# Two-layer attention and gated-MLP block with split-precision matrix products

A Trainium2 kernel in raw Bass, and a series of changes to it. Each change is traced through the code, then its result is given.

The kernel runs an even layer (eight attention heads beside a gated MLP) and an odd layer (sixteen heads) over 256 rows of width 1024, with residual additions and normalisation. `plan()` cuts the weight matrices into quarters and groups of PSUM banks. Weights arrive in three `w_raw` slots; the scalar engine rounds each quarter into `w_hi`, the vector engine puts the remainder into `w_lo`, and the tensor engine multiplies both parts. `steps()` gives one ordered list that the scalar and vector engines walk, each acting only on the steps it has a branch for, while counting semaphores order the engines against each other. For the first head set, the query and key banks are scaled by `rstd_rows` into `tanh`, copied as high parts into `q_stack` or `k_twice`, and their remainders stored separately.

## The inputs

The reference program's inputs, by name, type and shape:

~~~text
x: float32 [1, 256, 1024]
norm_g: float32 [2, 1024]
final_norm_g: float32 [1024]
ab_w_in: float32 [1, 1024, 3584]
ab_w_out: float32 [1, 1024, 1024]
gmlp_ln_g: float32 [1, 512]
gmlp_ln_b: float32 [1, 512]
gmlp_w_s: float32 [1, 4, 128, 128]
gmlp_b_s: float32 [1, 4, 128]
c_w_in: float32 [1, 1024, 4096]
c_w_out: float32 [1, 1024, 1024]
~~~

## The kernel

This version passes the check below. Parts that the changes do not touch are left out, as marked.

~~~python
import math
from contextlib import ExitStack
import concourse.bass as bass
from concourse import mybir
from concourse.alu_op_type import AluOpType as ALU
P = 128
SEQ = 256
TILES = SEQ // P
D = 1024
CHUNKS = D // P
BLOCK = 512
HALF_CHUNKS = CHUNKS // 2
HEAD = 64
EVEN_HEADS = 8
ODD_HEADS = 16
HEADS_OF_SET = 8
GROUPS = 4
EPS = 1e-6
SCALE = HEAD ** -0.5
MASKED = -1e30
GELU_C = math.sqrt(2.0 / math.pi)
GELU_A = 0.044715
RAW_SLOTS = 3
SPLIT_SLOTS = 9
SOON, AHEAD, RATE, MOST_TURNS, LAG = 4, 13, 2.0, 5.0, 2
LAST_ROUND = {2: 6, 3: 7, 4: 9, 5: 9, 6: 9, 7: 9, 8: 11, 9: 13, 10: 14, 11: 15, 12: 15, 13: 17, 14: 18, 15: 19, 16: 20,
              17: 21, 18: 22, 19: 23, 20: 25, 21: 26, 22: 28, 23: 30}
LAGS = {4: 0, 5: 0, 6: 0, 7: 0, 8: 1, 9: 1, 10: 1, 11: 1, 12: 4, 13: 4, 14: 1, 15: 1}
HEADS_AT = (
    ((10, 14, 19, 23),
     (7, 9, 10, 12, 14, 17, 19, 21),
     (3, 3, 6, 9, 10, 12, 13, 17)),
    ((9, 13, 15, 20),
     (5, 7, 9, 10, 13, 14, 15, 18),
     (3, 4, 6, 7, 10, 10, 13, 14)),
    ((8, 11, 14, 21),
     (4, 5, 8, 9, 11, 12, 14, 17),
     (3, 3, 4, 4, 9, 9, 13, 14)),
)
EVEN_AT = (
    (8, ("gelu_inner", 3)), (9, ("gelu_outer", 3)), (10, ("layer_norm", 0)), (13, ("layer_norm", 1)),
    (20, ("mix", 0)), (26, ("mix", 1)), (24, ("gating", 0)), (29, ("y_pair", 0)), (29, ("y_pair", 1)),
    (25, ("gelu_inner", 5)), (27, ("gelu_outer", 5)), (27, ("mix_u", 0)), (30, ("mix_u", 1)),
    (37, ("gating", 1)), (43, ("y_pair", 2)), (44, ("y_pair", 3)),
)
NORM_AT = (
    (-13, ("residual", 0, 0)), (-10, ("residual", 0, 1)), (-6, ("scale", 0)), (-3, ("hidden", 0)),
    (-2, ("residual", 1, 0)), (4, ("residual", 1, 1)), (5, ("scale", 1)), (12, ("hidden", 1)),
)
ODD_AT = (
    (1, ("gating", 2)), (4, ("y_pair", 4)), (7, ("y_pair", 5)), (19, ("gating", 3)), (21, ("y_pair", 6)),
    (22, ("y_pair", 7)),
)
END_AT = (
    (12, ("residual", 2, 0)), (11, ("residual", 2, 1)), (7, ("scale", 2)), (9, ("residual", 3, 0)),
)
ROWS_AT, WINDOWS_AT = (3, -1)
WARM = 9
def plan():
    halves, groups, items = [], [], []
    def whole(matrix, column, kind, place):
        g = len(groups)
        groups.append((kind, place))
        for part in range(2):
            h = len(halves)
            halves.append((matrix, part * HALF_CHUNKS, column))
            items.extend((g, h, q, None) for q in range(2))
    def output(matrix, parts):
        g = len(groups)
        groups.extend([("residual", 0), ("residual", 1)])
        for part in parts:
            h = len(halves)
            halves.extend((matrix, part * HALF_CHUNKS, c * BLOCK) for c in range(2))
            for tile in range(TILES):
                items.extend((g + tile, h + c, q, c) for c in range(2) for q in range(2))
    u, v, ga, q, k, vv, gb = (i * BLOCK for i in range(7))
    whole("even_in", vv, "value", 0)
    whole("even_in", k, "key", 0)
    whole("even_in", q, "query", 0)
    whole("even_in", v, "gelu", 1)
    whole("even_in", gb, "gate", 1)
    whole("even_in", u, "gelu", 0)
    whole("even_in", ga, "gate", 0)
    output("even_out", (1, 0))
    g, h = len(groups), len(halves)
    groups.extend([("value_tile", 0), ("value_tile", 1)])
    halves.extend(("odd_in", part * HALF_CHUNKS, 2 * D + c * BLOCK) for c in range(2) for part in range(2))
    for tile in range(TILES):
        items.extend((g + tile, h + i, q, i // 2) for i in range(4) for q in range(2))
    for c in range(2):
        whole("odd_in", c * BLOCK, "query", c)
        whole("odd_in", D + c * BLOCK, "key", c)
    for c in range(2):
        whole("odd_in", 3 * D + c * BLOCK, "gate", c)
    output("odd_out", (0, 1))
    return halves, groups, items
HALVES, GROUPS_OF_BANKS, ITEMS = plan()
FIRST_ODD = GROUPS_OF_BANKS.index(("value_tile", 0))
LAST_ITEM_OF_GROUP = {item[0]: n for n, item in enumerate(ITEMS)}
LAST_ITEM_OF_QUARTER = {2 * item[1] + item[2]: n for n, item in enumerate(ITEMS)}
VALUE_KINDS = ("value", "value_tile")
SPLIT_KINDS = ("query", "key")
def steps():
# ... lines 104 to 116 left out
    def at(position, *what):
        extra.setdefault(position, []).extend(what)
    def heads(heads_set, start):
        for stage, places in zip(("values", "transpose", "scores"), HEADS_AT[heads_set]):
            for n, place in enumerate(places):
                at(start + place, (stage, heads_set * len(places) + n))
# ... lines 123 to 133 left out
    for place, step in ODD_AT:
        at(2 * first_item[16] + place, step)
    end = 2 * len(ITEMS)
    for place, step in END_AT:
        at(end - place, step)
    first_use = {}
    for n, item in enumerate(ITEMS):
        first_use.setdefault(2 * item[1] + item[2], n)
    freed, turns, rounded = {}, 0.0, []
    for n, item in enumerate(ITEMS):
        if n >= 2:
            turns = min(turns + (RATE if item[3] is None else RATE / 2), MOST_TURNS)
        for half in range(2):
            while half == 0 and n >= 2 and split < 2 * len(HALVES):
                soon = first_use[split] <= n + SOON
                if split > LAST_ROUND.get(n, split):
                    break
                before = split - SPLIT_SLOTS
                if before >= 0 and freed.get(before, n) > n - 1:
                    break
                if not soon and (turns < 1.0 or first_use[split] > n + AHEAD):
                    break
                if split == 6:
                    out.append(("squares", 0))
                out.append(("round", split))
                rounded.append(split)
                split += 1
                turns = max(turns - 1.0, -1.0)
            lag = LAGS.get(n, LAG)
            while rounded and (len(rounded) > lag or first_use[rounded[0]] <= n + 1):
                out.append(("rest", rounded.pop(0)))
            out.extend(extra.pop(2 * n + half, ()))
            out.append(("product", n, half))
        if LAST_ITEM_OF_QUARTER[2 * item[1] + item[2]] == n:
            freed[2 * item[1] + item[2]] = n
        g = item[0]
        if LAST_ITEM_OF_GROUP[g] == n and GROUPS_OF_BANKS[g][0] not in ("gelu", "residual"):
            if g in (1, 2):
                out.append(("scale_heads", g))
                if g == 1:
                    out += [("round", split), ("rest", split)]
                    split += 1
                else:
                    out.append(("rest", rounded.pop(0)))
            out.append(("evacuate", g))
            if GROUPS_OF_BANKS[g][0] == "value":
                out.append(("rows_copy", 0))
    assert not extra, extra
    out.extend([("residual", 3, 1), ("scale", 3)])
    return out
def count_of_kind(kinds, group):
    return sum(k in kinds for k, _ in GROUPS_OF_BANKS[: group + 1])
def build(nc, x, x_turned, final_norm_g, ab_w_in, ab_w_out, gmlp_ln_g, gmlp_ln_b, gmlp_w_s, gmlp_b_s,
          c_w_in, c_w_out, out):
    fp32 = mybir.dt.float32
    fp32r = mybir.dt.float32r
    int32 = mybir.dt.int32
    ACT = mybir.ActivationFunctionType
    matrices = {"even_in": ab_w_in[0], "even_out": ab_w_out[0], "odd_in": c_w_in[0], "odd_out": c_w_out[0]}
# ... lines 193 to 195 left out
    N_HEADS = EVEN_HEADS + ODD_HEADS
    ctx = ExitStack()
    with ctx:
        def sb(name, shape, dtype=fp32):
            return ctx.enter_context(nc.sbuf_tensor(name, shape, dtype))
        def sem(name):
            return ctx.enter_context(nc.semaphore(name))
# ... lines 203 to 250 left out
        rel4 = gate[:, 0, 0, 0:2 * P].bitcast(int32)
        rel16 = gate[:, 0, 0, 2 * P:4 * P].bitcast(int32)
        rel_i = gate[:, 1, 0, 0:2 * P].bitcast(int32)
        n_held = gate[:, 1, 1, 0:2 * P]
        part_a = gate[:, 0, 1, 0:2 * P]
        part_b = gate[:, 0, 1, 2 * P:4 * P]
        in_window = gate[:, 1, 1, 2 * P:4 * P]
        banks = [ctx.enter_context(nc.psum_tensor(f"products{i}", [P, BLOCK], fp32)) for i in range(4)]
        score_banks = [ctx.enter_context(nc.psum_tensor(f"scores{i}", [P, BLOCK], fp32)) for i in range(2)]
        turn_bank = ctx.enter_context(nc.psum_tensor("turned", [P, BLOCK], fp32))
        value_bank = ctx.enter_context(nc.psum_tensor("attended", [P, BLOCK], fp32))
        w_loaded = [sem(f"w_loaded{i}") for i in range(RAW_SLOTS)]
        x_loaded = [sem(f"x_loaded{i}") for i in range(TILES)]
        gains_kept = sem("gains_kept")
        xT_loaded = [sem(f"xT_loaded{i}") for i in range(5)]
        xT_hi, xT_lo = sem("xT_hi"), sem("xT_lo")
        first_hi, first_lo = sem("first_hi"), sem("first_lo")
        first_squares = sem("first_squares")
        rstd_parts = sem("rstd_parts")
        ones_ready = sem("ones_ready")
        rows_turned, rows_ready = sem("rows_turned"), sem("rows_ready")
        heads_scaled = sem("heads_scaled")
        final_gain_loaded = sem("final_gain_loaded")
        ws_loaded, ln_loaded, bias_loaded = sem("ws_loaded"), sem("ln_loaded"), sem("bias_loaded")
        stored = sem("stored")
        hi_ready, lo_ready = sem("hi_ready"), sem("lo_ready")
        products_done = sem("products_done")
        act_emptied, dve_emptied = sem("act_emptied"), sem("dve_emptied")
        heads_high, heads_low = sem("heads_high"), sem("heads_low")
        low_cleared = sem("low_cleared")
        keys_twice = [sem(f"keys_twice{i}") for i in range(2)]
# ... lines 282 to 299 left out
        y_turned, y_hi, y_lo = sem("y_turned"), sem("y_hi"), sem("y_lo")
        def pair(group):
            return banks[2 * (group % 2)], banks[2 * (group % 2) + 1]
        def wait_emptied(engine, group):
            if GROUPS_OF_BANKS[group][0] in VALUE_KINDS:
                engine.wait_ge(act_emptied, count_of_kind(VALUE_KINDS, group))
            elif GROUPS_OF_BANKS[group][0] in SPLIT_KINDS:
                engine.wait_ge(heads_low, 2 * count_of_kind(SPLIT_KINDS, group))
            elif GROUPS_OF_BANKS[group][0] == "residual":
                engine.wait_ge(added, 2 * count_of_kind(("residual",), group))
            else:
                engine.wait_ge(dve_emptied, count_of_kind(("gate", "gelu"), group))
        def dve_emptied_before(group):
            return count_of_kind(("gate", "gelu"), group - 1)
        def tanh_writes_before(group):
            return TILES * dve_emptied_before(group)
        def value_column(head):
            return HEAD * (head if head < EVEN_HEADS else head - EVEN_HEADS)
        def rows_of(side):
            return slice(side * HEAD, (side + 1) * HEAD)
        def split_source(group):
            return (tanh[:, 0, :], tanh[:, 1, :]) if set_of_heads(group) == 0 else pair(group)
        def set_of_heads(group):
            return count_of_kind(SPLIT_KINDS, group - 1) // 2
        def heads_of(bank, side):
            return slice(4 * bank + side, 4 * bank + side + 3, 2)
        def y_place(n):
            first = (4, 6, 0, 2)[n] if n < HALF_CHUNKS else 2 * (n - HALF_CHUNKS)
            return first, (turn_bank if n in (1, 3, 7) else value_bank)
        block = ctx.enter_context(nc.Block())
        @block.sync
        def _(sp):
            for n, (matrix, chunk, column) in enumerate(HALVES):
# ... lines 333 to 342 left out
                if n == 1:
                    sp.dma_start(w_raw[:, 1, 0:2], rows[:, 0:2]).then_inc(w_first[2], 16)
                    sp.dma_start(xT[:, 6:8], rest_of_x[:, 6:8]).then_inc(xT_loaded[4], 16)
                    sp.dma_start(w_raw[:, 1, 2:4], rows[:, 2:4]).then_inc(w_loaded[1], 16)
                    continue
# ... lines 348 to 363 left out
        def _(pool):
# ... lines 365 to 367 left out
            nc.gpsimd.memset(mask_even[:], 0.0).then_inc(const_pool, 1)
            pool.wait_ge(const_pool, 1)
            nc.gpsimd.affine_select(out=ident[:], in_=ident[:], compare_op=ALU.not_equal, fill=1.0,
                                    base=0, pattern=[[-1, P]], channel_multiplier=1)
# ... lines 372 to 375 left out
            nc.gpsimd.memset(in_window, 1.0).then_inc(iota_ready, 1)
            pool.wait_ge(iota_ready, 1)
            nc.gpsimd.affine_select(out=in_window, in_=in_window, compare_op=ALU.is_ge, fill=0.0, base=0,
                                    pattern=[[1, 2 * P]], channel_multiplier=-1).then_inc(iota_ready, 1)
            def root_of_squares(n):
                first, second = sumsq[:, n, 0:1], sumsq[:, n, 1:2]
                nth = n - TILES
                pool.wait_ge(squares, 2 * nth + 1)
                nc.gpsimd.tensor_scalar(first, first, EPS, None, ALU.add).then_inc(with_eps, 1)
                pool.wait_ge(squares, 2 * nth + 2)
                pool.wait_ge(with_eps, 2 * nth + 1)
                nc.gpsimd.tensor_tensor(first, first, second, ALU.add).then_inc(with_eps, 1)
                pool.wait_ge(with_eps, 2 * nth + 2)
                nc.gpsimd.tensor_tensor(rstd[:, n:n + 1], first, power[:], ALU.pow).then_inc(rstd_ready, 1)
            def first_root():
                pool.wait_ge(first_squares, TILES)
                nc.gpsimd.tensor_scalar(mean_square[:], mean_square[:], EPS, None, ALU.add).then_inc(rstd_parts, 1)
                pool.wait_ge(rstd_parts, 1)
                nc.gpsimd.tensor_tensor(rstd[:, 0:TILES], mean_square[:], power[:].to_broadcast([P, TILES]),
                                        ALU.pow).then_inc(rstd_parts, 1)
                pool.wait_ge(rstd_parts, 2)
                nc.gpsimd.tensor_scalar(half_rstd[:], rstd[:, 0:TILES], 0.5, None, ALU.mult).then_inc(rstd_parts, 1)
                nc.gpsimd.tensor_scalar(gelu_rstd[:], rstd[:, 0:TILES], math.sqrt(GELU_C * GELU_A), None, ALU.mult)
                nc.gpsimd.tensor_scalar(ln_eps[:], mean_square[:], 4 * EPS, None, ALU.mult)
                pool.wait_ge(rstd_parts, 3)
                nc.gpsimd.tensor_tensor(quarter_rstd2[:], half_rstd[:], half_rstd[:], ALU.mult).then_inc(rstd_parts, 1)
            pool.wait_ge(xT_loaded[0], 16)
            nc.gpsimd.tensor_copy(gain_of[:], first_gain).then_inc(gains_kept, 1)
            def second_copy(heads_set, i):
                to = k_twice[heads_set]
                pool.wait_ge(heads_high, 4 * heads_set + (2 if heads_set else 0) + i + 1)
                for side in range(2):
                    nc.gpsimd.tensor_copy(to[rows_of(1 - side), heads_of(i, side), :],
                                          to[rows_of(side), heads_of(i, side), :].bitcast(fp32)
                                          ).then_inc(keys_twice[i], 1)
                    pool.wait_ge(keys_twice[i], 2 * heads_set + side + 1)
            first_root()
            nc.gpsimd.memset(k_low[:].bitcast(fp32), 0.0).then_inc(low_cleared, 1)
            pool.wait_ge(ws_loaded, 16)
            nc.gpsimd.affine_select(out=wsT, in_=wsT, compare_op=ALU.is_ge, fill=0.0, base=0,
                                    pattern=[[0, GROUPS], [1, P]], channel_multiplier=-1).then_inc(ws_masked, 1)
            pool.wait_ge(mask_built, 1)
            nc.gpsimd.affine_select(out=mask_odd[:], in_=mask_odd[:], compare_op=ALU.is_ge, fill=MASKED,
                                    base=P, pattern=[[-1, 2 * P]], channel_multiplier=1).then_inc(mask_built, 1)
            for i in range(2):
                pool.wait_ge(mask_built, 2)
                second_copy(0, i)
            for t in range(TILES):
                pool.wait_ge(stats2, t + 1)
                nc.gpsimd.tensor_tensor(meanvar[:, t, 1:2], meanvar[:, t, 1:2], ln_eps[:, t:t + 1],
                                        ALU.add).then_inc(ln_plus, 1)
                pool.wait_ge(ln_plus, 2 * t + 1)
                nc.gpsimd.tensor_tensor(rstd[:, 6 + t:7 + t], meanvar[:, t, 1:2], power[:],
                                        ALU.pow).then_inc(ln_plus, 1)
            root_of_squares(2)
            root_of_squares(3)
            for group in (1, 2):
                for i in range(2):
                    second_copy(group, i)
            pool.wait_ge(gated, 3)
            pool.dma_start(gain, final_norm_g[None, :].partition_broadcast(P)).then_inc(final_gain_loaded, 16)
            root_of_squares(4)
            root_of_squares(5)
        @block.scalar
        def _(act):
            nc.scalar.dma_start(first_x, x_turned[:, 0:2 * CHUNKS + SEQ]).then_inc(xT_loaded[0], 16)
            nc.scalar.dma_start(xT[:, 1:2], rest_of_x[:, 1:2]).then_inc(xT_loaded[1], 16)
            nc.scalar.dma_start(xT[:, 2:4], rest_of_x[:, 2:4]).then_inc(xT_loaded[2], 16)
            nc.scalar.dma_start(xT[:, 4:6], rest_of_x[:, 4:6]).then_inc(xT_loaded[3], 16)
            act.wait_ge(const_pool, 1)
            nc.scalar.activation(rstd[:, 0:1], power[:], ACT.Tanh)
            def square_sum(n, c):
                t = n % TILES
                nc.scalar.activation(tanh[:, t, :], h[:, t, c * BLOCK:(c + 1) * BLOCK], ACT.Square,
                                     scale=D ** -0.5, accum_out=sumsq[:, n, c:c + 1]).then_inc(squares, 1)
            def hidden_high(t):
                act.wait_ge(gains_kept, 1)
                for i, bank in enumerate((score_banks, (turn_bank, value_bank))[t]):
                    act.wait_ge(hidden_turned, 2 * t + i + 1)
                    for c in range(4):
                        gain_col = CHUNKS + 4 * i + c
                        last = nc.scalar.mul(hnT_hi[:, 4 * i + c, t * P:(t + 1) * P], bank[:, c * P:(c + 1) * P],
                                             gain_of[:, gain_col:gain_col + 1])
                    last.then_inc(hidden_hi, 1)
            for step in order:
                what, n = step[0], step[1]
                if what == "turned_x":
                    act.wait_ge(xT_loaded[0], 16)
                    act.wait_ge(xT_loaded[(0, 1, 2, 2, 3, 3, 4, 4)[n]], 16)
                    nc.scalar.mul(hnT_hi[:, n, :], xT[:, n, :] if n else xT_0,
                                  first_gain[:, n:n + 1]).then_inc(xT_hi, 1)
                elif what == "squares":
                    whole = tanh[:].rearrange("p t c -> p (t c)")
                    for t in range(TILES):
                        act.wait_ge(x_loaded[t], 16)
                        if t:
                            act.wait_ge(first_squares, t)
                        nc.scalar.activation(whole, h[:, t, :], ACT.Square, scale=D ** -0.5,
                                             accum_out=mean_square[:, t:t + 1]).then_inc(first_squares, 1)
                elif what == "first_round":
                    act.wait_ge((w_first[0], w_first[1], w_first[3], w_loaded[0])[n], 16)
                    nc.scalar.copy(w_hi[:, n // 2, n % 2, :], w_raw[:, 0, n, :]).then_inc((first_hi, hi_ready)[n % 2], 1)
                elif what == "rows_copy":
                    act.wait_ge(rows_turned, 1)
                    nc.scalar.copy(rstd_rows[:], turn_bank[:, 0:SEQ]).then_inc(rows_ready, 1)
                elif what == "round":
                    half, quarter = n // 2, n % 2
                    if n == 2:
                        act.wait_ge(w_first[2], 16)
                    else:
                        act.wait_ge(w_loaded[half % RAW_SLOTS], 16 * (half // RAW_SLOTS + 1))
                    if n >= SPLIT_SLOTS:
                        act.wait_ge(products_done, LAST_ITEM_OF_QUARTER[n - SPLIT_SLOTS] + 1)
                    part = slice(2 * quarter, 2 * quarter + 2)
                    nc.scalar.copy(w_hi[:, n % SPLIT_SLOTS, :, :],
                                   w_raw[:, half % RAW_SLOTS, part, :]).then_inc(hi_ready, 1)
                elif what == "evacuate":
                    kind, place = GROUPS_OF_BANKS[n]
                    act.wait_ge(products_done, LAST_ITEM_OF_GROUP[n] + 1)
                    if kind in SPLIT_KINDS:
                        to = (q_stack if kind == "query" else k_twice)[set_of_heads(n)]
                        for i, bank in enumerate(split_source(n)):
                            if set_of_heads(n) == 0:
                                act.wait_ge(heads_scaled, 2 * count_of_kind(SPLIT_KINDS, n - 1) + i + 1)
                            for side in range(2):
                                rows = rows_of(side)
                                last = nc.scalar.copy(to[rows, heads_of(i, side), :],
                                                      bank[rows, :].rearrange("p (a b) -> p a b", b=SEQ))
                            last.then_inc(heads_high, 1)
                    elif kind == "value":
                        act.wait_ge(rstd_parts, 2)
                        for t, bank in enumerate(pair(n)):
                            last = nc.scalar.mul(v[:, t, 0:BLOCK], bank[:], rstd[:, t:t + 1])
# ... lines 509 to 513 left out
                    elif kind == "gate":
                        if dve_emptied_before(n):
                            act.wait_ge(dve_emptied, dve_emptied_before(n))
                        for t, bank in enumerate(pair(n)):
                            half = half_rstd[:, t:t + 1] if n < FIRST_ODD else 0.5
                            if t == 0 and n < FIRST_ODD:
                                act.wait_ge(rstd_parts, 4)
                            nc.scalar.activation(tanh[:, t, :], bank[:], ACT.Tanh, scale=half).then_inc(tanh_ready, 1)
                elif what == "gelu_inner":
                    act.wait_ge(products_done, LAST_ITEM_OF_GROUP[n] + 1)
                    if dve_emptied_before(n):
                        act.wait_ge(dve_emptied, dve_emptied_before(n))
                    act.wait_ge(rstd_parts, 4)
                    for t, bank in enumerate(pair(n)):
                        nc.scalar.activation(y[:, t, 0:BLOCK], bank[:], ACT.Square,
                                             scale=gelu_rstd[:, t:t + 1]).then_inc(squared, 1)
                elif what == "gelu_outer":
                    first = TILES * sum(k == "gelu" for k, _ in GROUPS_OF_BANKS[:n])
                    for t in range(TILES):
                        act.wait_ge(inner_ready, first + t + 1)
                        nc.scalar.activation(tanh[:, t, :], y[:, t, 0:BLOCK], ACT.Tanh,
                                             scale=rstd[:, t:t + 1]).then_inc(tanh_ready, 1)
                elif what == "scores":
                    act.wait_ge(masked, n + 1)
                    for t, (a, b) in enumerate(((0, P), (P, 3 * P))):
                        last = nc.scalar.activation(probs[:, n % 2, a:b], probs[:, n % 2, a:b], ACT.Exp,
# ... lines 540 to 542 left out
                elif what == "transpose":
                    act.wait_ge(probs_turned, n + 1)
                    if n >= 2:
                        act.wait_ge(values_done, n // 2)
                    nc.scalar.copy(probsT[:, n % 2, :], turn_bank[:, 0:3 * P]).then_inc(probsT_ready, 1)
                elif what == "y_pair":
                    act.wait_ge(y_turned, n + 1)
                    chunk, bank = y_place(n)
                    nc.scalar.copy(yT_hi[:, chunk:chunk + 2, :],
                                   bank[:].rearrange("p (a b) -> p a b", b=SEQ)).then_inc(y_hi, 1)
                elif what == "residual":
                    act.wait_ge(added, 2 * n + step[2] + 1)
                    if n or step[2]:
                        act.wait_ge(squares, 2 * n + step[2])
                    square_sum(n + 2, step[2])
                elif what == "hidden":
                    hidden_high(n)
                elif what == "scale" and n >= 2:
                    act.wait_ge(rstd_ready, n + 1)
                    act.wait_ge(with_gain, n - 1)
                    cols = hn[:, n % TILES, BLOCK:D]
                    nc.scalar.mul(cols, cols, rstd[:, n + 2:n + 3]).then_inc(final_act, 1)
        @block.vector
        def _(dve):
            def chain(instruction, semaphore, value):
                instruction.then_inc(semaphore, 1)
                dve.wait_ge(semaphore, value)
# ... lines 570 to 582 left out
            def scale_tile(n, times):
# ... lines 584 to 594 left out
                for c in range(times):
                    cols = slice(c * BLOCK, (c + 1) * BLOCK)
                    nc.vector.tensor_scalar(hn[:, t, cols], source[:, t, cols], rstd[:, n:n + 1], None,
                                            ALU.mult).then_inc(scaled, 1)
            def hidden_low(t):
                dve.wait_ge(gains_kept, 1)
                for i, bank in enumerate((score_banks, (turn_bank, value_bank))[t]):
                    dve.wait_ge(hidden_hi, 2 * t + i + 1)
                    for c in range(4):
                        gain_col = CHUNKS + 4 * i + c
                        place = (slice(None), 4 * i + c, slice(t * P, (t + 1) * P))
                        last = nc.vector.scalar_tensor_tensor(
                            out=hnT_lo[place], in0=bank[:, c * P:(c + 1) * P], scalar=gain_of[:, gain_col:gain_col + 1],
                            in1=hnT_hi[place].bitcast(fp32), op0=ALU.mult, op1=ALU.subtract)
                    last.then_inc(hidden_ready, 1)
            for step in order:
                what, n = step[0], step[1]
                if what == "rest":
                    half, quarter = n // 2, n % 2
                    dve.wait_ge(hi_ready, n + 1)
                    part = slice(2 * quarter, 2 * quarter + 2)
                    nc.vector.tensor_tensor(w_lo[:, n % SPLIT_SLOTS, :, :], w_raw[:, half % RAW_SLOTS, part, :],
                                            w_hi[:, n % SPLIT_SLOTS, :, :].bitcast(fp32),
                                            ALU.subtract).then_inc(lo_ready, 1)
                elif what == "first_rest":
                    dve.wait_ge((first_hi, hi_ready)[n % 2], n // 2 + 1)
                    nc.vector.tensor_tensor(w_lo[:, n // 2, n % 2, :], w_raw[:, 0, n, :],
                                            w_hi[:, n // 2, n % 2, :].bitcast(fp32),
                                            ALU.subtract).then_inc((first_lo, lo_ready)[n % 2], 1)
                elif what == "turned_x":
                    dve.wait_ge(xT_hi, n + 1)
                    nc.vector.scalar_tensor_tensor(
                        out=hnT_lo[:, n, :], in0=xT[:, n, :] if n else xT_0, scalar=first_gain[:, n:n + 1],
                        in1=hnT_hi[:, n, :].bitcast(fp32), op0=ALU.mult, op1=ALU.subtract).then_inc(xT_lo, 1)
                elif what == "scale_heads":
                    banks_before = 2 * count_of_kind(SPLIT_KINDS, n - 1)
                    dve.wait_ge(products_done, LAST_ITEM_OF_GROUP[n] + 1)
                    dve.wait_ge(rows_ready, 1)
                    if banks_before:
                        dve.wait_ge(heads_high, banks_before)
                        dve.wait_ge(heads_low, banks_before)
                    for i, bank in enumerate(pair(n)):
                        nc.vector.tensor_tensor(
                            tanh[:, i, :].rearrange("p (a b) -> p a b", b=SEQ),
                            bank[:].rearrange("p (a b) -> p a b", b=SEQ),
                            rstd_rows[:].unsqueeze(1).to_broadcast([P, 2, SEQ]), ALU.mult).then_inc(heads_scaled, 1)
                elif what == "evacuate" and GROUPS_OF_BANKS[n][0] in SPLIT_KINDS:
                    heads_set = set_of_heads(n)
                    banks_before = 2 * count_of_kind(SPLIT_KINDS, n - 1)
                    if GROUPS_OF_BANKS[n][0] == "key":
                        dve.wait_ge(low_cleared, 1)
                        if heads_set:
                            dve.wait_ge(scores_done, HEADS_OF_SET * heads_set)
                    for i, bank in enumerate(split_source(n)):
                        dve.wait_ge(heads_high, banks_before + i + 1)
                        for side in range(2):
                            rows, those = rows_of(side), heads_of(i, side)
                            if GROUPS_OF_BANKS[n][0] == "query":
                                high = q_stack[heads_set][rows, those, :]
                                to = q_stack[heads_set][rows_of(1 - side), those, :]
                            else:
                                high = k_twice[heads_set][rows, those, :]
                                to = k_low[rows, those, :]
                            last = nc.vector.tensor_tensor(to, bank[rows, :].rearrange("p (a b) -> p a b", b=SEQ),
                                                           high.bitcast(fp32), ALU.subtract)
                        last.then_inc(heads_low, 1)
                elif what == "evacuate" and GROUPS_OF_BANKS[n][0] == "gate":
                    for t, bank in enumerate(pair(n)):
# ... lines 663 to 684 left out
                elif what == "layer_norm":
# ... lines 686 to 691 left out
                    nc.vector.scalar_tensor_tensor(out=vt, in0=vt, scalar=meanvar[:, n, 0:1], in1=ln_g,
                                                   op0=ALU.subtract, op1=ALU.mult).then_inc(centred, 1)
                    dve.wait_ge(centred, n + 1)
                    dve.wait_ge(ln_plus, 2 * n + 2)
                    nc.vector.scalar_tensor_tensor(out=vt, in0=vt, scalar=rstd[:, 6 + n:7 + n], in1=ln_b,
                                                   op0=ALU.mult, op1=ALU.add).then_inc(v_normed, 1)
                elif what == "mix_u":
                    dve.wait_ge(mix_done, n + 1)
# ... lines 700 to 741 left out
                elif what == "values":
# ... lines 743 to 746 left out
                    nc.vector.tensor_tensor(
                        y[:, :, column:column + 2 * HEAD].rearrange("p t (a d) -> p a t d", a=2),
                        value_bank[:, 0:4 * HEAD].rearrange("p (a t d) -> p a t d", a=2, t=TILES),
                        rden[:, pair_of, :].unsqueeze(3).to_broadcast([P, 2, TILES, HEAD]),
                        ALU.mult).then_inc(attended, 1)
                elif what == "y_pair":
                    chunk, bank = y_place(n)
# ... lines 754 to 772 left out
            def turn(to, of):
                return nc.tensor.matmul(to, of, ident[:], is_transpose=True, start=True, stop=True)
            def hidden_turn(t):
                for i, bank in enumerate((score_banks, (turn_bank, value_bank))[t]):
                    pe.wait_ge(scaled, 2 * t + i + 1)
                    for c in range(4):
                        last = turn(bank[:, c * P:(c + 1) * P], hn[:, t, (4 * i + c) * P:(4 * i + c + 1) * P])
                    last.then_inc(hidden_turned, 1)
# ... lines 781 to 935 left out
_NAMES = ("x", "x_turned", "final_norm_g", "ab_w_in", "ab_w_out", "gmlp_ln_g", "gmlp_ln_b", "gmlp_w_s",
          "gmlp_b_s", "c_w_in", "c_w_out")
def kernel(**inputs):
# ... lines 939 to 948 left out
    for name in _NAMES:
        a = np.ascontiguousarray(laid[name])
        arrays[f"in_{name}"] = a
        args.append(nc.dram_tensor(f"in_{name}", a.shape, mybir.dt.from_np(a.dtype), kind="ExternalInput").ap())
    out = nc.dram_tensor("out_0", (1, SEQ, D), mybir.dt.float32, kind="ExternalOutput").ap()
# ... lines 954 to 957 left out
~~~

## The check

Each version is built for the chip and then run in the instruction-level simulator with its race detector on. The run must end, and the outputs must be finite and agree with the reference within bounds. A version can fail by a data race (a PSUM bank conflict among them), a semaphore race, a deadlock, NaN or inf, wrong values, a read of memory that it has not written, or a refusal by the build. The simulator fills memory that was never written with NaN and refuses most reads of bytes that still belong to an earlier tile.

## Change 1, to the kernel above

~~~diff
--- before.py
+++ after.py
@@ -23,9 +23,6 @@
 RAW_SLOTS = 3
 SPLIT_SLOTS = 9
 SOON, AHEAD, RATE, MOST_TURNS, LAG = 4, 13, 2.0, 5.0, 2
-LAST_ROUND = {2: 6, 3: 7, 4: 9, 5: 9, 6: 9, 7: 9, 8: 11, 9: 13, 10: 14, 11: 15, 12: 15, 13: 17, 14: 18, 15: 19, 16: 20,
-              17: 21, 18: 22, 19: 23, 20: 25, 21: 26, 22: 28, 23: 30}
-LAGS = {4: 0, 5: 0, 6: 0, 7: 0, 8: 1, 9: 1, 10: 1, 11: 1, 12: 4, 13: 4, 14: 1, 15: 1}
 HEADS_AT = (
     ((10, 14, 19, 23),
      (7, 9, 10, 12, 14, 17, 19, 21),
@@ -75,8 +72,8 @@
                 items.extend((g + tile, h + c, q, c) for c in range(2) for q in range(2))
     u, v, ga, q, k, vv, gb = (i * BLOCK for i in range(7))
     whole("even_in", vv, "value", 0)
+    whole("even_in", q, "query", 0)
     whole("even_in", k, "key", 0)
-    whole("even_in", q, "query", 0)
     whole("even_in", v, "gelu", 1)
     whole("even_in", gb, "gate", 1)
     whole("even_in", u, "gelu", 0)
@@ -146,8 +143,6 @@
         for half in range(2):
             while half == 0 and n >= 2 and split < 2 * len(HALVES):
                 soon = first_use[split] <= n + SOON
-                if split > LAST_ROUND.get(n, split):
-                    break
                 before = split - SPLIT_SLOTS
                 if before >= 0 and freed.get(before, n) > n - 1:
                     break
@@ -159,7 +154,7 @@
                 rounded.append(split)
                 split += 1
                 turns = max(turns - 1.0, -1.0)
-            lag = LAGS.get(n, LAG)
+            lag = LAG + {12: 2, 13: 2, 14: 2, 15: 1}.get(n, 0)
             while rounded and (len(rounded) > lag or first_use[rounded[0]] <= n + 1):
                 out.append(("rest", rounded.pop(0)))
             out.extend(extra.pop(2 * n + half, ()))
@@ -168,13 +163,6 @@
             freed[2 * item[1] + item[2]] = n
         g = item[0]
         if LAST_ITEM_OF_GROUP[g] == n and GROUPS_OF_BANKS[g][0] not in ("gelu", "residual"):
-            if g in (1, 2):
-                out.append(("scale_heads", g))
-                if g == 1:
-                    out += [("round", split), ("rest", split)]
-                    split += 1
-                else:
-                    out.append(("rest", rounded.pop(0)))
             out.append(("evacuate", g))
             if GROUPS_OF_BANKS[g][0] == "value":
                 out.append(("rows_copy", 0))
@@ -403,7 +391,7 @@
             nc.gpsimd.tensor_copy(gain_of[:], first_gain).then_inc(gains_kept, 1)
             def second_copy(heads_set, i):
                 to = k_twice[heads_set]
-                pool.wait_ge(heads_high, 4 * heads_set + (2 if heads_set else 0) + i + 1)
+                pool.wait_ge(heads_high, 4 * heads_set + 2 + i + 1)
                 for side in range(2):
                     nc.gpsimd.tensor_copy(to[rows_of(1 - side), heads_of(i, side), :],
                                           to[rows_of(side), heads_of(i, side), :].bitcast(fp32)
@@ -641,6 +629,17 @@
                 elif what == "evacuate" and GROUPS_OF_BANKS[n][0] in SPLIT_KINDS:
                     heads_set = set_of_heads(n)
                     banks_before = 2 * count_of_kind(SPLIT_KINDS, n - 1)
+                    if heads_set == 0:
+                        dve.wait_ge(products_done, LAST_ITEM_OF_GROUP[n] + 1)
+                        dve.wait_ge(rows_ready, 1)
+                        if banks_before:
+                            dve.wait_ge(heads_high, banks_before)
+                            dve.wait_ge(heads_low, banks_before)
+                        for i, bank in enumerate(pair(n)):
+                            nc.vector.tensor_tensor(
+                                tanh[:, i, :].rearrange("p (a b) -> p a b", b=SEQ),
+                                bank[:].rearrange("p (a b) -> p a b", b=SEQ),
+                                rstd_rows[:].unsqueeze(1).to_broadcast([P, 2, SEQ]), ALU.mult).then_inc(heads_scaled, 1)
                     if GROUPS_OF_BANKS[n][0] == "key":
                         dve.wait_ge(low_cleared, 1)
                         if heads_set:
~~~

The change puts the query block before the key block, drops the `LAST_ROUND` and `LAGS` tables, moves the `scale_heads` work into the vector engine's evacuation, and changes `second_copy`'s wait value. Two things are to be checked: whether `second_copy`'s value of `heads_high` is reached only after the key rows it copies are written, and whether the scalar and vector evacuations can each meet the other's waits on `heads_scaled` and `heads_high`.

`plan()` now numbers the groups value 0, query 1, key 2; the later sets have query and key at 11, 12 and 13, 14. The scalar engine adds two to `heads_high` per split group, one per bank, so the first query gives 1 and 2 and the first key 3 and 4. `4 * heads_set + 2 + i + 1` is 3 + i, 7 + i and 11 + i. Each is the increment on the second of key bank i's two copies, so the rows are written.

In `evacuate`, for set 0, the vector engine waits for `products_done` and `rows_ready`, scales both banks, and only then waits on its own group's `heads_high`. `rows_copy` precedes group 1 in the list. For query, `heads_scaled` reaches 1 and 2, then `heads_high` 1 and 2. For key, `heads_high` 2 and `heads_low` 2 guard the overwrite of `tanh`, then `heads_scaled` reaches 3 and 4. No circle closes.

The append of `scale_heads` is deleted, so each bank of set 0 is scaled once. `freed.get(before, n) > n - 1` still holds each round behind its slot's last product.

Verdict: it passes the check.

Result: the version passed the check.

## Change 2, to the kernel above

~~~diff
--- before.py
+++ after.py
@@ -460,10 +460,11 @@
             for step in order:
                 what, n = step[0], step[1]
                 if what == "turned_x":
+                    if n < 2:
+                        continue
                     act.wait_ge(xT_loaded[0], 16)
-                    act.wait_ge(xT_loaded[(0, 1, 2, 2, 3, 3, 4, 4)[n]], 16)
-                    nc.scalar.mul(hnT_hi[:, n, :], xT[:, n, :] if n else xT_0,
-                                  first_gain[:, n:n + 1]).then_inc(xT_hi, 1)
+                    act.wait_ge(xT_loaded[(2, 2, 3, 3, 4, 4)[n - 2]], 16)
+                    nc.scalar.mul(hnT_hi[:, n, :], xT[:, n, :], first_gain[:, n:n + 1]).then_inc(xT_hi, 1)
                 elif what == "squares":
                     whole = tanh[:].rearrange("p t c -> p (t c)")
                     for t in range(TILES):
~~~

The change makes the scalar engine skip the first two `turned_x` steps, so that its remaining ones scale only chunks 2 to 7 into `hnT_hi`. Two things are to be checked: whether chunks 0 and 1 of `hnT_hi` are written before anything reads them, and whether every wait on `xT_hi`, the vector engine's `n + 1` included, is reached by the increments that remain and stands for the chunk it guards.

The scalar engine's `turned_x` steps 0 and 1 wrote chunks 0 and 1 of `hnT_hi`; both now run `continue`. `hidden_high` also writes these chunks, but behind `hidden_turned`, which follows `scaled` after a residual. The vector engine keeps all eight `turned_x` steps and reads `in1=hnT_hi[:, n, :].bitcast(fp32)` in each, chunk 0 included. No writer stands in front of that first read.

Its guard is `dve.wait_ge(xT_hi, n + 1)`, which is 1 at n = 0. The first increment of `xT_hi` now comes from chunk 2, whose waits are `xT_loaded[0]` and `xT_loaded[2]`, both counted by loads that the scalar engine itself starts. The value 1 therefore means that chunk 2 is finished. The vector engine passes the wait and reads chunk 0, which nothing has written.

A second fault lies behind it. Six increments remain, while steps 6 and 7 ask for 7 and 8, so those waits are never met. The vector engine reaches step 0 before step 6, so the read of unwritten `hnT_hi` is met first.

Verdict: it reads memory that it has not written, or goes out of bounds.

Result: the version read memory that it had not written, or went out of bounds.

~~~text
RuntimeError: Attempt to read data for sbuf tensor hnT_hi (id: 13) accessed memory that's uninitialized
~~~

## Change 3, on top of change 1

~~~diff
--- before.py
+++ after.py
@@ -72,8 +72,8 @@
                 items.extend((g + tile, h + c, q, c) for c in range(2) for q in range(2))
     u, v, ga, q, k, vv, gb = (i * BLOCK for i in range(7))
     whole("even_in", vv, "value", 0)
+    whole("even_in", k, "key", 0)
     whole("even_in", q, "query", 0)
-    whole("even_in", k, "key", 0)
     whole("even_in", v, "gelu", 1)
     whole("even_in", gb, "gate", 1)
     whole("even_in", u, "gelu", 0)
@@ -614,18 +614,6 @@
                     nc.vector.scalar_tensor_tensor(
                         out=hnT_lo[:, n, :], in0=xT[:, n, :] if n else xT_0, scalar=first_gain[:, n:n + 1],
                         in1=hnT_hi[:, n, :].bitcast(fp32), op0=ALU.mult, op1=ALU.subtract).then_inc(xT_lo, 1)
-                elif what == "scale_heads":
-                    banks_before = 2 * count_of_kind(SPLIT_KINDS, n - 1)
-                    dve.wait_ge(products_done, LAST_ITEM_OF_GROUP[n] + 1)
-                    dve.wait_ge(rows_ready, 1)
-                    if banks_before:
-                        dve.wait_ge(heads_high, banks_before)
-                        dve.wait_ge(heads_low, banks_before)
-                    for i, bank in enumerate(pair(n)):
-                        nc.vector.tensor_tensor(
-                            tanh[:, i, :].rearrange("p (a b) -> p a b", b=SEQ),
-                            bank[:].rearrange("p (a b) -> p a b", b=SEQ),
-                            rstd_rows[:].unsqueeze(1).to_broadcast([P, 2, SEQ]), ALU.mult).then_inc(heads_scaled, 1)
                 elif what == "evacuate" and GROUPS_OF_BANKS[n][0] in SPLIT_KINDS:
                     heads_set = set_of_heads(n)
                     banks_before = 2 * count_of_kind(SPLIT_KINDS, n - 1)
~~~

The change puts the key block back before the query block and deletes the vector engine's `scale_heads` branch, leaving `second_copy`'s wait as it was. Two things are to be checked: whether `steps()` emits no step that needs the deleted branch, and whether `second_copy`'s value of `heads_high` covers the key rows it copies and can be reached without waiting on the copy itself.

The version it starts from has no line left that appends `("scale_heads", g)` after groups 1 and 2. The scaling stands in the vector engine's `evacuate`, under `if heads_set == 0:`, and there it covers both banks of both groups. A branch whose step name is never emitted does nothing in the `if`/`elif` chain, so the deleted branch takes no work with it.

With key as group 1 and query as group 2, `heads_high` counts 1 and 2 for key, 3 and 4 for query. `second_copy` for set 0 waits for 3 + i. That is past the key's 2, so the key rows are written; it is merely later than they need. Sets 1 and 2 wait for 7 + i and 11 + i, the key groups 12 and 14.

Values 3 and 4 come from the query evacuation. It needs `products_done`, `heads_scaled` 3 and 4, and for those `heads_high` 2 and `heads_low` 2 from the key. The key's `heads_low` needs `low_cleared`, which the pool engine increments before any `second_copy`. Nothing in this chain waits on `keys_twice`, so the pool's wait is met.

Verdict: it passes the check.

Result: the version passed the check.

## Change 4, on top of change 3

~~~diff
--- before.py
+++ after.py
@@ -52,7 +52,7 @@
     (12, ("residual", 2, 0)), (11, ("residual", 2, 1)), (7, ("scale", 2)), (9, ("residual", 3, 0)),
 )
 ROWS_AT, WINDOWS_AT = (3, -1)
-WARM = 9
+WARM = 8
 def plan():
     halves, groups, items = [], [], []
     def whole(matrix, column, kind, place):
@@ -72,8 +72,8 @@
                 items.extend((g + tile, h + c, q, c) for c in range(2) for q in range(2))
     u, v, ga, q, k, vv, gb = (i * BLOCK for i in range(7))
     whole("even_in", vv, "value", 0)
+    whole("even_in", q, "query", 0)
     whole("even_in", k, "key", 0)
-    whole("even_in", q, "query", 0)
     whole("even_in", v, "gelu", 1)
     whole("even_in", gb, "gate", 1)
     whole("even_in", u, "gelu", 0)
@@ -448,10 +448,11 @@
             for step in order:
                 what, n = step[0], step[1]
                 if what == "turned_x":
+                    if n < 2:
+                        continue
                     act.wait_ge(xT_loaded[0], 16)
-                    act.wait_ge(xT_loaded[(0, 1, 2, 2, 3, 3, 4, 4)[n]], 16)
-                    nc.scalar.mul(hnT_hi[:, n, :], xT[:, n, :] if n else xT_0,
-                                  first_gain[:, n:n + 1]).then_inc(xT_hi, 1)
+                    act.wait_ge(xT_loaded[(2, 2, 3, 3, 4, 4)[n - 2]], 16)
+                    nc.scalar.mul(hnT_hi[:, n, :], xT[:, n, :], first_gain[:, n:n + 1]).then_inc(xT_hi, 1)
                 elif what == "squares":
                     whole = tanh[:].rearrange("p t c -> p (t c)")
                     for t in range(TILES):
@@ -610,6 +611,11 @@
                                             w_hi[:, n // 2, n % 2, :].bitcast(fp32),
                                             ALU.subtract).then_inc((first_lo, lo_ready)[n % 2], 1)
                 elif what == "turned_x":
+                    if n < 2:
+                        dve.wait_ge(xT_loaded[0], 16)
+                        dve.wait_ge(xT_loaded[n], 16)
+                        nc.vector.tensor_scalar(hnT_hi[:, n, :], xT[:, n, :] if n else xT_0, first_gain[:, n:n + 1],
+                                                None, ALU.mult).then_inc(xT_hi, 1)
                     dve.wait_ge(xT_hi, n + 1)
                     nc.vector.scalar_tensor_tensor(
                         out=hnT_lo[:, n, :], in0=xT[:, n, :] if n else xT_0, scalar=first_gain[:, n:n + 1],
~~~

The change sets `WARM` to 8, puts the query block first, and moves the first two `hnT_hi` chunks to the vector engine, which increments `xT_hi` alongside the scalar engine. Two things are to be checked: whether each awaited value of `xT_hi` stands for the same finished chunks however the two engines interleave, and whether `second_copy`'s wait on `heads_high` covers the key rows in the new order.

`xT_hi` now has two incrementing engines: the vector engine for chunks 0 and 1, the scalar engine for chunks 2 to 7. That makes eight, so every wait up to 8 is reached. The scalar engine's `turned_x` steps wait only on `xT_loaded` semaphores, never on the vector engine, so chunk 2's increment can come before, between or after the vector engine's two.

At n = 0 the vector engine writes `hnT_hi[:, 0, :]` and then runs `dve.wait_ge(xT_hi, n + 1)`, a wait for 1. Its own multiply can meet that, and so can the scalar engine's chunk 2. In the second case the wait can pass while chunk 0 is still being written, and `scalar_tensor_tensor` reads it. The Trainium skill's VectorE page states that consecutive instructions of this engine do not make a read after a write safe without a semaphore. The count of 1 thus does not identify a chunk, and the semaphore is raced.

With query first, `heads_high` is 1, 2 for query and 3, 4 for key. `second_copy` waits for 3 + i, so that place holds.

Verdict: it fails with a semaphore race.

Result: the version failed with a semaphore race.

~~~text
SemaphoreRace: Activation (I-265) increments semaphore 111:xT_hi from 2 to 3 and is not ordered after DVE (I-801)'s wait for it >= 1, which can be met by DVE (I-799) (incremented it to 1) and also by this update: on hardware the wait may pass after either.
~~~

## Change 5, on top of change 3

~~~diff
--- before.py
+++ after.py
@@ -23,6 +23,9 @@
 RAW_SLOTS = 3
 SPLIT_SLOTS = 9
 SOON, AHEAD, RATE, MOST_TURNS, LAG = 4, 13, 2.0, 5.0, 2
+LAST_ROUND = {2: 6, 3: 7, 4: 9, 5: 9, 6: 9, 7: 9, 8: 11, 9: 13, 10: 14, 11: 15, 12: 15, 13: 17, 14: 18, 15: 19, 16: 20,
+              17: 21, 18: 22, 19: 23, 20: 25, 21: 26, 22: 28, 23: 30}
+LAGS = {4: 0, 5: 0, 6: 0, 7: 0, 8: 1, 9: 1, 10: 1, 11: 1, 12: 4, 13: 4, 14: 1, 15: 1}
 HEADS_AT = (
     ((10, 14, 19, 23),
      (7, 9, 10, 12, 14, 17, 19, 21),
@@ -143,6 +146,8 @@
         for half in range(2):
             while half == 0 and n >= 2 and split < 2 * len(HALVES):
                 soon = first_use[split] <= n + SOON
+                if split > LAST_ROUND.get(n, split):
+                    break
                 before = split - SPLIT_SLOTS
                 if before >= 0 and freed.get(before, n) > n - 1:
                     break
@@ -154,7 +159,7 @@
                 rounded.append(split)
                 split += 1
                 turns = max(turns - 1.0, -1.0)
-            lag = LAG + {12: 2, 13: 2, 14: 2, 15: 1}.get(n, 0)
+            lag = LAGS.get(n, LAG)
             while rounded and (len(rounded) > lag or first_use[rounded[0]] <= n + 1):
                 out.append(("rest", rounded.pop(0)))
             out.extend(extra.pop(2 * n + half, ()))
@@ -163,6 +168,13 @@
             freed[2 * item[1] + item[2]] = n
         g = item[0]
         if LAST_ITEM_OF_GROUP[g] == n and GROUPS_OF_BANKS[g][0] not in ("gelu", "residual"):
+            if g in (1, 2):
+                out.append(("scale_heads", g))
+                if g == 1:
+                    out += [("round", split), ("rest", split)]
+                    split += 1
+                else:
+                    out.append(("rest", rounded.pop(0)))
             out.append(("evacuate", g))
             if GROUPS_OF_BANKS[g][0] == "value":
                 out.append(("rows_copy", 0))
@@ -391,7 +403,7 @@
             nc.gpsimd.tensor_copy(gain_of[:], first_gain).then_inc(gains_kept, 1)
             def second_copy(heads_set, i):
                 to = k_twice[heads_set]
-                pool.wait_ge(heads_high, 4 * heads_set + 2 + i + 1)
+                pool.wait_ge(heads_high, 4 * heads_set + (2 if heads_set else 0) + i + 1)
                 for side in range(2):
                     nc.gpsimd.tensor_copy(to[rows_of(1 - side), heads_of(i, side), :],
                                           to[rows_of(side), heads_of(i, side), :].bitcast(fp32)
~~~

The change restores the `LAST_ROUND` and `LAGS` schedule, the emitted `scale_heads` steps with their extra round and rests, and the smaller `second_copy` wait for the first set. Two things are to be checked: whether each bank of groups 1 and 2 is scaled into `tanh` exactly once without a `scale_heads` branch, and whether the inserted round and rests keep `hi_ready` and `lo_ready` in quarter order.

Key is group 1 and query group 2. The emitted `("scale_heads", g)` equals no `what` that the scalar or vector chain compares, so it does nothing there. The vector engine's `evacuate` scales `pair(n)` under `if heads_set == 0:`, two banks for each group, taking `heads_scaled` to 2 and then 4, the values the scalar copies wait for. `heads_high` 2 and `heads_low` 2 guard `tanh` before group 2. `second_copy` waits for i + 1 in set 0, which is key bank i.

Early quarters are first used by the item of their own number. `LAST_ROUND` is 9 for n = 4 to 7, and quarter 9 is `soon` at n = 5, so `split` is 10 after item 7. `LAGS` of 0 has emptied `rounded`; the inserted round and rest take quarter 10 right after 9, and its slot needs `products_done` 2, long past. At n = 11 quarter 15 is rounded and lag 1 leaves only it, so the pop rests 15 after 14. Both counters reach q + 1 for quarter q, and no inserted round or rest waits on `heads_scaled` or `heads_high`.

Verdict: it passes the check.

Result: the version passed the check.
